# Expert blocks of the MoE stage reordered across groups, with the output scatter-adds counted on two semaphores and two kept in flight

A Trainium2 kernel in raw Bass, reviewed for correctness before it was run.

## The reference

~~~python
import jax, jax.numpy as jnp
from jax import lax
import numpy as np
D_MODEL = 1024
BATCH = 1
SEQ = 1024
DEPTH = 1
DEC_BATCH = 8
DEC_SEQ = 1
PAST_LEN = 8192
PAGE_SIZE = 128
EPS = 1e-6
POOL_GROUPS = 4
POOL_IN = D_MODEL // 2
POOL_GC = POOL_IN // POOL_GROUPS
POOL_OUT_GC = D_MODEL // POOL_GROUPS
POOL_WINDOWS = (2, 4, 8, 16)
POOL_HIST = max(POOL_WINDOWS) - 1
RET_HEADS = 4
RET_DK = D_MODEL // 8
RET_DV = D_MODEL // RET_HEADS
RET_CHUNK = 128
ROPE_BASE = 10000.0
N_GROUPS = 4
EXPERTS_PER_GROUP = 8
N_EXPERTS = N_GROUPS * EXPERTS_PER_GROUP
TOP_K_EXPERT = 2
D_EXPERT = D_MODEL // 4
MOE_BLOCK = 128
QK_W = RET_HEADS * RET_DK
V_W = RET_HEADS * RET_DV
IN_SPLITS = (POOL_IN, POOL_IN + QK_W, POOL_IN + 2 * QK_W, POOL_IN + 2 * QK_W + V_W, POOL_IN + 2 * QK_W + V_W + D_MODEL)
IN_WIDTH = POOL_IN + 2 * QK_W + V_W + 2 * D_MODEL
kernel_name = 'hybrid_pool_retention_hmoe_step'
def rmsnorm(x, g):
    xf = x.astype(jnp.float32)
    inv = lax.rsqrt(jnp.mean(xf * xf, axis=-1, keepdims=True) + EPS)
    return (xf * inv * g.astype(jnp.float32)).astype(x.dtype)
def rotary(x, pos):
    half = x.shape[-1] // 2
    freqs = ROPE_BASE ** (-jnp.arange(half, dtype=jnp.float32) / half)
    ang = pos[:, None] * freqs[None, :]
    cos = jnp.cos(ang)[None, :, None, :]
    sin = jnp.sin(ang)[None, :, None, :]
    x1, x2 = x[..., :half], x[..., half:]
    return jnp.concatenate([x1 * cos - x2 * sin, x1 * sin + x2 * cos], axis=-1)
def pool_mixer(u, hist, hist_valid, w_pool, pool_scale):
    B, L, _ = u.shape
    full = jnp.concatenate([hist.astype(u.dtype), u], axis=1)
    valid = jnp.concatenate([hist_valid.astype(jnp.float32), jnp.ones((L,), jnp.float32)])
    cs = jnp.pad(jnp.cumsum(full.astype(jnp.float32), axis=1), ((0, 0), (1, 0), (0, 0)))
    cv = jnp.pad(jnp.cumsum(valid), (1, 0))
    hi = POOL_HIST + 1
    groups = []
    for g, w in enumerate(POOL_WINDOWS):
        sl = slice(g * POOL_GC, (g + 1) * POOL_GC)
        s = cs[:, hi:hi + L, sl] - cs[:, hi - w:hi - w + L, sl]
        n = cv[hi:hi + L] - cv[hi - w:hi - w + L]
        groups.append(s / n[None, :, None] - u[:, :, sl].astype(jnp.float32))
    pooled = jnp.stack(groups, axis=2)
    out = jnp.einsum('blgc,gcd->blgd', pooled, w_pool.astype(jnp.float32)).reshape(B, L, D_MODEL)
    out = out * pool_scale.astype(jnp.float32)
    new_hist = full[:, -POOL_HIST:]
    return out, new_hist
def retention(q, k, v, s0):
    B, L, H, _ = q.shape
    C = RET_CHUNK if L % RET_CHUNK == 0 else L
    n = L // C
    log_g = jnp.log(1.0 - jnp.exp2(-5.0 - jnp.arange(H, dtype=jnp.float32)))
    i = jnp.arange(C, dtype=jnp.float32)
    diff = i[:, None] - i[None, :]
    dmask = jnp.where(diff >= 0, jnp.exp(jnp.maximum(diff, 0.0)[None] * log_g[:, None, None]), 0.0)
    xi = jnp.exp((i[:, None] + 1.0) * log_g[None, :])
    zeta = jnp.exp((C - 1.0 - i)[:, None] * log_g[None, :])
    g_chunk = jnp.exp(C * log_g)
    def to_chunks(a):
        return jnp.moveaxis(a.reshape((B, n, C) + a.shape[2:]), 1, 0)
    def step(s, qkv):
        qc, kc, vc = qkv
        scores = jnp.einsum('bihk,bjhk->bhij', qc, kc) * dmask[None]
        o = (jnp.einsum('bhij,bjhv->bihv', scores, vc)
             + jnp.einsum('bihk,bhkv->bihv', qc, s) * xi[None, :, :, None])
        s = g_chunk[None, :, None, None] * s + jnp.einsum('bjhk,bjhv->bhkv', kc * zeta[None, :, :, None], vc)
        return s, o
    s_new, o = lax.scan(step, s0, (to_chunks(q), to_chunks(k), to_chunks(v)))
    o = jnp.moveaxis(o, 0, 1).reshape(B, L, H, v.shape[-1])
    return o, s_new
def head_group_norm(o, gain):
    B, L, H, DV = o.shape
    mu = jnp.mean(o, axis=-1, keepdims=True)
    var = jnp.mean(jnp.square(o - mu), axis=-1, keepdims=True)
    o = (o - mu) * lax.rsqrt(var + EPS)
    return o.reshape(B, L, H * DV) * gain.astype(jnp.float32)
def hier_moe(h, w_grp, w_exp, w1, w3, w2):
    T, D = h.shape
    logits_g = jnp.einsum('td,dg->tg', h, w_grp).astype(jnp.float32)
    p_grp = jax.nn.softmax(logits_g, axis=-1)
    g_idx = jnp.argmax(logits_g, axis=-1)
    p_g = jnp.take_along_axis(p_grp, g_idx[:, None], axis=1)[:, 0]
    logits_e = jnp.einsum('td,dge->tge', h, w_exp).astype(jnp.float32)
    le = jnp.take_along_axis(logits_e, g_idx[:, None, None], axis=1)[:, 0]
    top_v, top_i = lax.top_k(le, TOP_K_EXPERT)
    p_e = jax.nn.softmax(top_v, axis=-1)
    expert = g_idx[:, None] * EXPERTS_PER_GROUP + top_i
    weight = p_g[:, None] * p_e
    A = T * TOP_K_EXPERT
    a_exp = expert.reshape(A).astype(jnp.int32)
    a_w = weight.reshape(A)
    a_tok = jnp.repeat(jnp.arange(T, dtype=jnp.int32), TOP_K_EXPERT)
    order = jnp.argsort(a_exp)
    s_exp, s_tok, s_w = a_exp[order], a_tok[order], a_w[order]
    counts = jnp.bincount(a_exp, length=N_EXPERTS)
    padded = ((counts + MOE_BLOCK - 1) // MOE_BLOCK) * MOE_BLOCK
    pad_end = jnp.cumsum(padded)
    pad_start = pad_end - padded
    start = jnp.cumsum(counts) - counts
    slot = pad_start[s_exp] + (jnp.arange(A, dtype=jnp.int32) - start[s_exp])
    n_blocks = -(-A // MOE_BLOCK) + N_EXPERTS
    n_slots = n_blocks * MOE_BLOCK
    slot_tok = jnp.zeros((n_slots,), jnp.int32).at[slot].set(s_tok)
    slot_w = jnp.zeros((n_slots,), jnp.float32).at[slot].set(s_w)
    block_exp = jnp.minimum(jnp.searchsorted(pad_end, jnp.arange(n_blocks) * MOE_BLOCK, side='right'), N_EXPERTS - 1)
    def run_block(args):
        tok, w, e = args
        xb = h[tok]
        a = jax.nn.silu(xb @ w1[e]) * (xb @ w3[e])
        return ((a @ w2[e]).astype(jnp.float32) * w[:, None]).astype(h.dtype)
    out_blocks = lax.map(run_block, (slot_tok.reshape(n_blocks, MOE_BLOCK), slot_w.reshape(n_blocks, MOE_BLOCK), block_exp))
    return jax.ops.segment_sum(out_blocks.reshape(n_slots, D), slot_tok, num_segments=T)
def layer(x, pool_hist, pool_valid, ret_state, pos0, g_mix, w_in, w_pool, pool_scale, ret_gn, w_out, g_ffn, w_grp, w_exp, w1, w3, w2):
    B, L, _ = x.shape
    h = rmsnorm(x, g_mix)
    z = h @ w_in
    u, q, k, v, ga, gb = jnp.split(z, IN_SPLITS, axis=-1)
    pool_out, new_hist = pool_mixer(u, pool_hist, pool_valid, w_pool, pool_scale)
    pos = (pos0 + jnp.arange(L)).astype(jnp.float32)
    qf = rotary(q.astype(jnp.float32).reshape(B, L, RET_HEADS, RET_DK), pos)
    kf = rotary(k.astype(jnp.float32).reshape(B, L, RET_HEADS, RET_DK), pos) * (RET_DK ** -0.5)
    vf = v.astype(jnp.float32).reshape(B, L, RET_HEADS, RET_DV)
    ret, s_new = retention(qf, kf, vf, ret_state.astype(jnp.float32))
    ret_out = head_group_norm(ret, ret_gn)
    mixed = (jax.nn.sigmoid(ga.astype(jnp.float32)) * pool_out
             + jax.nn.sigmoid(gb.astype(jnp.float32)) * ret_out).astype(x.dtype)
    x = x + mixed @ w_out
    h2 = rmsnorm(x, g_ffn).reshape(B * L, D_MODEL)
    x = x + hier_moe(h2, w_grp, w_exp, w1, w3, w2).reshape(B, L, D_MODEL)
    return x, new_hist, s_new
def setup_inputs(seed: int = 0) -> dict:
    key = jax.random.key(seed)
    ks = jax.random.split(key, 18)
    def nrm(k, shape, scale):
        return jax.random.normal(k, shape, jnp.float32) * scale
    return {
        'x_prompt': nrm(ks[0], (BATCH, SEQ, D_MODEL), 1.0),
        'x_sample': nrm(ks[1], (DEC_BATCH, DEC_SEQ, D_MODEL), 1.0),
        'state_pool': nrm(ks[2], (DEPTH, DEC_BATCH, POOL_HIST, POOL_IN), 1.0),
        'state_ret': nrm(ks[3], (DEPTH, DEC_BATCH, RET_HEADS, RET_DK, RET_DV), 0.5),
        'g_mix': 1.0 + nrm(ks[4], (DEPTH, D_MODEL), 0.05),
        'w_in': nrm(ks[5], (DEPTH, D_MODEL, IN_WIDTH), D_MODEL ** -0.5),
        'w_pool': nrm(ks[6], (DEPTH, POOL_GROUPS, POOL_GC, POOL_OUT_GC), POOL_GC ** -0.5),
        'pool_scale': 1.0 + nrm(ks[7], (DEPTH, D_MODEL), 0.1),
        'ret_gn': 1.0 + nrm(ks[8], (DEPTH, D_MODEL), 0.05),
        'w_out': nrm(ks[9], (DEPTH, D_MODEL, D_MODEL), D_MODEL ** -0.5),
        'g_ffn': 1.0 + nrm(ks[10], (DEPTH, D_MODEL), 0.05),
        'w_grp': nrm(ks[11], (DEPTH, D_MODEL, N_GROUPS), D_MODEL ** -0.5),
        'w_exp': nrm(ks[12], (DEPTH, D_MODEL, N_GROUPS, EXPERTS_PER_GROUP), D_MODEL ** -0.5),
        'w1': nrm(ks[13], (DEPTH, N_EXPERTS, D_MODEL, D_EXPERT), D_MODEL ** -0.5),
        'w3': nrm(ks[14], (DEPTH, N_EXPERTS, D_MODEL, D_EXPERT), D_MODEL ** -0.5),
        'w2': nrm(ks[15], (DEPTH, N_EXPERTS, D_EXPERT, D_MODEL), D_EXPERT ** -0.5),
        'g_final': 1.0 + nrm(ks[16], (D_MODEL,), 0.05),
    }
def reference(x_prompt, x_sample, state_pool, state_ret, g_mix, w_in, w_pool, pool_scale, ret_gn, w_out, g_ffn, w_grp, w_exp, w1, w3, w2, g_final):
    bp = x_prompt.shape[0]
    yp, ys = x_prompt, x_sample
    pool_p, ret_p, pool_s, ret_s = [], [], [], []
    for l in range(DEPTH):
        params = (g_mix[l], w_in[l], w_pool[l], pool_scale[l], ret_gn[l], w_out[l], g_ffn[l], w_grp[l], w_exp[l], w1[l], w3[l], w2[l])
        yp, hp, sp = layer(yp, jnp.zeros((bp, POOL_HIST, POOL_IN), yp.dtype), jnp.zeros((POOL_HIST,), jnp.float32),
                           jnp.zeros((bp, RET_HEADS, RET_DK, RET_DV), jnp.float32), 0, *params)
        ys, hs, ss = layer(ys, state_pool[l], jnp.ones((POOL_HIST,), jnp.float32), state_ret[l], PAST_LEN, *params)
        pool_p.append(hp)
        ret_p.append(sp)
        pool_s.append(hs)
        ret_s.append(ss)
    y_prompt = rmsnorm(yp, g_final)
    y_sample = rmsnorm(ys, g_final)
    new_pool_prompt = jnp.stack(pool_p, axis=0)
    new_ret_prompt = jnp.stack(ret_p, axis=0)
    new_pool_sample = jnp.stack(pool_s, axis=0)
    new_ret_sample = jnp.stack(ret_s, axis=0)
    return (y_prompt, y_sample, new_pool_prompt, new_ret_prompt, new_pool_sample, new_ret_sample)
_drawn_inputs = setup_inputs
def setup_inputs(seed=0):
    import zlib
    import numpy as np
    out = dict(_drawn_inputs(seed))
    spreads = {}
    factors = {}
    for name, (base, spread) in spreads.items():
        noise = np.random.default_rng([zlib.crc32(name.encode()), seed]).standard_normal(out[name].shape)
        drawn = base * np.exp(spread * noise) if base else spread * noise
        out[name] = __import__('jax').numpy.asarray(drawn.astype(out[name].dtype))
    for name, factor in factors.items():
        out[name] = (out[name] * factor).astype(out[name].dtype)
    return out
~~~

## The kernel before

This version passed the check below.

Parts that the change does not touch are left out, as marked.

~~~python
from contextlib import ExitStack
import numpy as np
import concourse.bass as bass
from concourse import mybir
F32 = mybir.dt.float32
F32R = mybir.dt.float32r
BF16 = mybir.dt.bfloat16
I32 = mybir.dt.int32
U32 = mybir.dt.uint32
ALU = mybir.AluOpType
ACT = mybir.ActivationFunctionType
AX = mybir.AxisListType.X
P = 128
D = 1024
KT = D // P
SEQ, NB, NTOK = 1024, 8, 1032
NT = 9
CH = SEQ // P
TC = NTOK // 3
H = 4
DV = 256
EPS = 1e-6
HIST = 15
SPAN = HIST + SEQ + 16 * NB
LAST = NTOK - P
Q3 = 96
NE, EPG, FE = 32, 8, 256
SPILL = 16
NBLK = NE + SPILL
SLOTS = 4
MAGIC = float(0x5F3759DF)
PAST = 8192
HCW = 2 * P + 16 + 8
HSTEP = 20
HS = 120 + HSTEP * KT
# ... lines 36 to 76 left out
IDENT, BEFORE, ONES, PLACE = 0, P, 2 * P, 3 * P
REV = 4 * P
THR = REV + 8
PAIR = THR + 8
LIVE = PAIR + 2 * NT
TILE = LIVE + 2 * NT
QMASK = TILE + 2 * NT
KMASK = QMASK + NB * 32
IOTA = KMASK + NB
MISC = IOTA + SPILL + 4
# ... lines 87 to 95 left out
class Steps:
    def __init__(self, eng, sem, carrier=None):
        self.eng, self.sem, self.carrier, self.base, self.n = eng, sem, carrier, 0, 0
    def do(self, ins):
# ... lines 100 to 102 left out
        if self.carrier is not None:
            self.eng.sem_inc(self.carrier, 1)
    def round_(self, start, index, per):
        self.base, self.n = start + index * per, 0
def newton_rsqrt(steps, eng, half, y, t, rounds=3):
# ... lines 108 to 113 left out
NEWTON = 5
def rsqrt_columns(steps, eng, mean, root, half, y, t):
    eng.tensor_scalar(half, mean, -0.5, -0.5 * EPS, ALU.mult, ALU.add)
    steps.do(eng.reciprocal(y, root))
# ... lines 118 to 123 left out
def step_kernel(nc, x_prompt, x_sample, state_pool, state_ret, g_mix, w_in, w_pool, pool_scale, ret_gn,
# ... lines 125 to 130 left out
    mixed_d = nc.dram_tensor("mixed_d", [NTOK, D], F32).ap()
    h2_d = nc.dram_tensor("h2_d", [NTOK, D], F32).ap()
    sum_d = nc.dram_tensor("sum_d", [NTOK, D], F32).ap()
    with ExitStack() as ctx:
        def sem(name):
            return ctx.enter_context(nc.semaphore(name))
        banks = [ctx.enter_context(nc.psum_tensor(f"bank{i}", [P, 512], F32)) for i in range(8)]
        base = -(-nc.sbuf_base // 32) * 32
        size = (nc.sbuf_top - base) // 32 * 32
        ctx.enter_context(nc.sbuf_tensor("arena", [P, size // 4], F32))
# ... lines 141 to 268 left out
        SS, MS, RS = 0, 9, 18
        HX, TX = 27, 36
        STAT, MEAN, VAR, GUESS, HALF, TMP, NOW, GCOL, EPSC, GFCOL = 48, 54, 55, 56, 57, 58, 60, 72, 80, 84
        LOGIT, TABLE, TOTAL = 0, 128, 320
        GROUP = 3 * P
        FIRST = [(j, tc) for tc in range(3) for j in range(3)]
        def group_cols(g):
            return slice(g * GROUP, min((g + 1) * GROUP, NTOK))
        def root_of_means(act, a, b):
            return act.activation(small[:, MS + a:MS + b], small[:, SS + a:SS + b], ACT.Sqrt,
                                  bias=small[:, EPSC:EPSC + 1])
        def turned(g, k):
# ... lines 281 to 299 left out
        wo_in = [sem(f"w_out_in{k}") for k in range(3, KT)]
        mi_in = [sem(f"mixed_in{i}") for i in range(2)]
        xr_in = [sem(f"x_again_in{i}") for i in range(2)]
        h2_out = [sem(f"h2_out{i}") for i in range(2)]
        x2_out = sem("x2_out")
        route_in = sem("router_weights_in")
        w13_in = [sem(f"w13_in{i}") for i in range(SLOTS)]
        w2_in = [sem(f"w2_in{i}") for i in range(SLOTS)]
        xg_in = [sem(f"xg_in{i}") for i in range(SLOTS)]
        sum_out = sem("sum_out")
        y_out = sem("y_out")
        mix_out = [sem(f"mixed_out{i}") for i in range(2)]
        by_pe = {n: sem(n) for n in (
            "xt_mm", "g_col_mm", "uqk_mm", "g_mm", "v_mm", "kt_mm", "sc_mm", "o_mm", "kv_mm", "skv_mm", "so_mm",
            "ht_mm", "ut_mm", "ct_mm", "w_mm", "wo_used", "t2_mm", "gf_mm", "l_mm", "count_mm", "list_mm",
            "spill_mm", "xt2_mm",
            "at_mm", "up_used", "down_used")}
        by_act = {n: sem(n) for n in (
            "sq_done", "h_hi", "w_hi", "u_ev", "hist_ev", "ut_ev", "kz_ev", "v_ev", "sig_done",
# ... lines 319 to 321 left out
        by_dve = {n: sem(n) for n in (
            "zeroed", "normed", "g_col", "now_ready", "h_lo", "w_lo", "qk_ev", "wp_ready", "pool_ready", "scm_done", "qx_done",
            "state_new", "rstd_done", "o_used", "on_ready", "pg_ready", "kblk_done", "gates_sum", "s_upd",
            "m_lo", "x2_done", "h2_done", "h2b_ev", "wr_done", "exp_ready", "chosen_done", "before_done",
            "hot_done", "routed", "spill_known", "spill_hot", "spill_built", "up_lo", "down_lo", "xT_lo_ev", "a_done", "aT_lo_ev", "slot_w",
            "y_done")}
        by_pool = {n: sem(n) for n in (
            "sgn_done", "sum_done", "icol_done",
            "parts_ready")}
        by_sp = {n: sem(n) for n in ("head_stored",)}
        S = {**by_pe, **by_act, **by_dve, **by_pool, **by_sp}
        steps_dve, steps_f, steps_front = sem("steps_dve"), sem("steps_f"), sem("steps_front")
        steps_c, steps_spill = sem("steps_c"), sem("steps_spill")
        carrier = {n: sem(f"carry_{n}") for n in ("pool", "sp", "dve")}
        def begin(eng, own):
            for s in own.values():
                eng.sem_inc(s, 1)
        def after(n):
            return max(n, 0) + 1 if isinstance(n, int) else n + 1
        def carried(eng, who):
            eng.sem_inc(carrier[who], 1)
        block = ctx.enter_context(nc.Block())
# ... lines 344 to 355 left out
        def slot_count(h, q):
            return 16 * (6 * h + q // 3 + 1 - 4 * (0 if isinstance(h, int) and h == 0 else 1))
        def is_first(t, n):
            return isinstance(t, int) and t < n
        def row_tile(buf, t):
            return buf[:, t, :] if isinstance(t, int) else buf[:, bass.ds(t, 1), :].rearrange("p a n -> p (a n)")
# ... lines 362 to 386 left out
        def of_expert(w, e):
            return w[0, e] if isinstance(e, int) else w[0, bass.ds(e, 1)].rearrange("a d f -> (a d) f")
        def up_weights(sp, e, s):
            for j, w in enumerate((w1, w3)):
                sp.dma_start(w13[s][:, j, :, :].rearrange("p k f -> p (k f)"),
                             of_expert(w, e).rearrange("(p k) f -> p (k f)", p=P)).then_inc(w13_in[s], 16)
        def down_weights(sp, e, s):
            sp.dma_start(w2t[s][:, :, :].rearrange("p i n -> p (i n)"),
                         of_expert(w2, e).rearrange("(p i) n -> p (i n)", p=P)).then_inc(w2_in[s], 16)
        ROUND = 2 * SLOTS
        ROUNDS = (NE - 1) // ROUND
        def blocks(eng, step):
            for s in range(ROUND):
                step(s, s, 0)
            with eng.Fori(1, ROUNDS) as g:
                for s in range(ROUND):
                    step(ROUND * g + s, s, g)
            for s in range(NE - ROUND * ROUNDS):
                step(ROUND * ROUNDS + s, s, ROUNDS)
        def uses(s, g):
            return 2 * g + s // SLOTS + 1
        MAIN_USES = [len(range(s, NE, SLOTS)) for s in range(SLOTS)]
        UPS, DOWNS = KT // 2, 2
        def up_piece(s, q):
            two = slice(2 * q, 2 * q + 2)
            return w13[s][:, :, two, :], w13_hi[:, two, :, :].rearrange("p k j f -> p j k f"), w13_lo[s][:, :, two, :]
        def down_piece(s, q):
            at = (slice(None), slice(None), slice(q * 512, (q + 1) * 512))
            return w2t[s][at], w2_hi[:, 2 * q:2 * q + 2, :], w2_lo[s][at]
        def spilled(eng, step, build=None):
            eng.wait_ge(S["spill_known"], after(1))
            many = eng.value_load(spill[0:1, 2 * SPILL:2 * SPILL + 1], min_val=0, max_val=SPILL)
            with eng.If(many > 0):
                if build is not None:
                    build()
                eng.wait_ge(S["spill_built"], after(1))
# ... lines 423 to 428 left out
        ORDER = [CH] + list(range(CH))
# ... lines 430 to 433 left out
        NORM_GROUPS = ((0, 3), (3, 6), (6, 8), (8, 9))
        TAIL = [step for g, (a, b) in enumerate(NORM_GROUPS)
# ... lines 436 to 438 left out
        def load_mixed(sp, t):
# ... lines 440 to 443 left out
            if t == CH:
                sp.dma_start(mi[s][0:NB, :], mixed_d[SEQ:NTOK, :]).then_inc(mi_in[s], 16)
            else:
                sp.dma_start(mi[s][:, :], mixed_d[t * P:(t + 1) * P, :]).then_inc(mi_in[s], 16)
# ... lines 448 to 455 left out
        def first_loads_c(sp, i):
            if i == 0:
                sp.wait_ge(S["v_mm"], after(9 * H))
                load_mixed(sp, 0)
                load_wout_rest(sp)
            elif i == 1:
                sp.wait_ge(S["qk_ev"], after(6 * H))
                load_x(sp, 0)
                load_mixed(sp, 1)
            elif i == 3:
                load_mixed(sp, 2)
                load_x(sp, 1)
        def stage_c_sp(sp):
# ... lines 469 to 478 left out
            def weights(b, s, g):
                if is_first(b, 2):
                    sp.wait_ge(S["wo_used"], after(b + 1))
                elif is_first(b, 3):
                    sp.wait_ge(S["w_mm"], after(NT))
                elif is_first(b, 4):
                    sp.wait_ge(S["h2_done"], after(NT))
                    sp.wait_ge(x2_out, 16 * NT)
                    sp.wait_ge(xg_in[0], 16)
                else:
                    sp.wait_ge(S["up_used"], after(KT * (b - SLOTS + 1)))
                    if not isinstance(b, int):
                        carried(sp, "sp")
                up_weights(sp, b, s % SLOTS)
                if is_first(b, 1):
                    return
                if not is_first(b, SLOTS + 1):
                    sp.wait_ge(S["down_used"], after(4 * (b - SLOTS)))
                    if not isinstance(b, int):
                        carried(sp, "sp")
                down_weights(sp, b - 1, (s - 1) % SLOTS)
            sp.dma_start(gfin_b[:, :], g_final.unsqueeze(0).to_broadcast([P, D])).then_inc(gains_in, 16)
            blocks(sp, weights)
            sp.wait_ge(S["down_used"], after(4 * (NE - SLOTS)))
            down_weights(sp, NE - 1, (NE - 1) % SLOTS)
            def more(b, i):
                sp.wait_ge(S["down_used"], after(4 * b))
                carried(sp, "sp")
                e = sp.value_load(spill[0:1, bass.ds(i + SPILL, 1)], min_val=0, max_val=NE - 1)
                up_weights(sp, e, 0)
                down_weights(sp, e, 0)
            spilled(sp, more)
            sp.wait_ge(S["parts_ready"], after(1))
            for n, t in enumerate(ORDER):
# ... lines 513 to 520 left out
        def stage_c_act(act):
# ... lines 522 to 536 left out
            def mean(t):
                act.wait_ge(S["x2_done"], after(2 * t + 2))
                act.wait_ge(S["sq2_done"], after(t))
                act.activation(junk_c[:, :], x2[:, t, :], ACT.Square, scale=D ** -0.5,
                               accum_out=small[:, SS + t:SS + t + 1]).then_inc(S["sq2_done"], 1)
                act.wait_ge(S["sq2_done"], after(t + 1))
                root_of_means(act, t, t + 1).then_inc(S["root2_done"], 1)
# ... lines 544 to 553 left out
            def up_high(b, s, g, q):
                if q == 0:
                    act.wait_ge(w13_in[s % SLOTS], 32 * uses(s, g))
                if not is_first(b, 1):
                    act.wait_ge(S["up_used"], after(KT * (b - 1) + 2 * q + 2))
                whole_w, hi, _ = up_piece(s % SLOTS, q)
                act.activation(hi, whole_w, ACT.Copy).then_inc(S["up_hi"], 1)
            def down_high(b, slot, used, q):
# ... lines 562 to 565 left out
                act.activation(hi, whole_w, ACT.Copy).then_inc(S["down_hi"], 1)
            def x_high(b, s2):
                for n in range(2):
                    act.wait_ge(S["xt2_mm"], after(2 * b + n + 1))
                    if n == 0:
                        act.wait_ge(S["up_used"], after(KT * (b - 1)))
                    act.activation(xT[s2][0][:, 4 * n:4 * n + 4, :].rearrange("p k n -> p (k n)"), banks[n][:, :],
                                   ACT.Copy).then_inc(S["xT_hi_ev"], 1)
            def sigmoid(b, s2):
                act.wait_ge(S["up_used"], after(KT * (b + 1)))
                act.wait_ge(S["a_done"], after(b - 1))
                act.activation(sig[s2][:, :], banks[2 + s2][:, 0:FE], ACT.Silu).then_inc(S["sig2_done"], 1)
            def a_high(b, s2):
                act.wait_ge(S["at_mm"], after(b + 1))
                act.wait_ge(S["down_used"], after(4 * (b - 1)))
                act.activation(aT[s2][0][:, :, :].rearrange("p i n -> p (i n)"), banks[4][:, 0:2 * P], ACT.Copy)\
                    .then_inc(S["aT_hi_ev"], 1)
            def y_out_of_psum(b, s2):
                if is_first(b, 1):
                    act.wait_ge(S["slot_w"], after(1))
                end = isinstance(b, int) and b == NE - 1
                if not end:
                    act.wait_ge(S["down_used"], after(4 * (b + 1)))
                for n in range(2):
                    if end:
                        act.wait_ge(S["down_used"], after(4 * b + 2 * n + 2))
                    act.activation(yb[s2][:, n * 512:(n + 1) * 512], banks[5 + n][:, :], ACT.Identity,
                                   scale=slot_w[:, bass.ds(b, 1)]).then_inc(S["y_ev"], 1)
            def y_stored(b):
                if not is_first(b, 2):
                    act.wait_ge(sum_out, 16 * (b - 1))
            def step_m(b, s, g):
                if isinstance(b, int) and b == NE - 1:
                    y_stored(b - 1)
                    y_out_of_psum(b - 1, (s - 1) % 2)
                    down_high(b, s % SLOTS, uses(s, g), 0)
                    sigmoid(b, s % 2)
                    down_high(b, s % SLOTS, uses(s, g), 1)
                    a_high(b, s % 2)
                    return
                for q in range(3):
                    up_high(b + 1, s + 1, g, q)
                sigmoid(b, s % 2)
                x_high(b + 1, (s + 1) % 2)
                for q in range(3, UPS):
                    up_high(b + 1, s + 1, g, q)
                if not is_first(b, 1):
                    y_stored(b - 1)
                    y_out_of_psum(b - 1, (s - 1) % 2)
                a_high(b, s % 2)
                for q in range(DOWNS):
                    down_high(b, s % SLOTS, uses(s, g), q)
            act.wait_ge(S["w_mm"], after(NT))
            for q in range(UPS):
                up_high(0, 0, 0, q)
            act.wait_ge(S["exp_ready"], after(1))
            act.activation(e4[:, :, :], e4[:, :, :], ACT.Exp).then_inc(S["exp_done"], 1)
            act.activation(vec[:, 6, :], vec[:, 5, :], ACT.Exp).then_inc(S["exp_done"], 1)
            act.activation(small[:, EPSC + 1:EPSC + 2], small[:, EPSC:EPSC + 1], ACT.Silu)
            x_high(0, 0)
            blocks(act, step_m)
            y_stored(NE - 1)
            y_out_of_psum(NE - 1, (NE - 1) % 2)
            def more(b, i):
                act.wait_ge(w13_in[0], 32 * (MAIN_USES[0] + i + 1))
                for q in range(UPS):
                    act.wait_ge(S["up_used"], after(KT * (b - 1) + 2 * q + 2))
                    whole_w, hi, _ = up_piece(0, q)
                    act.activation(hi, whole_w, ACT.Copy).then_inc(S["up_hi"], 1)
                x_high(b, 0)
                sigmoid(b, 0)
                a_high(b, 0)
                for q in range(DOWNS):
                    down_high(b, 0, MAIN_USES[0] + i + 1, q)
                act.wait_ge(sum_out, 16 * b)
                y_out_of_psum(b, 0)
            spilled(act, more)
            act.activation(small[:, EPSC + 1:EPSC + 2], small[:, EPSC:EPSC + 1], ACT.Sqrt)
            for n in range(NT):
                r = rows_of(n)
                act.wait_ge(rows_in[n], 48 if n == CH else 32)
                act.wait_ge(S["sq3_done"], after(n))
                act.activation(junk_f[r, :], x2[r, ORDER[n], :], ACT.Square, scale=D ** -0.5,
                               accum_out=small[r, SS + n:SS + n + 1]).then_inc(S["sq3_done"], 1)
                for a, b in NORM_GROUPS:
                    if b == n + 1:
                        act.wait_ge(S["sq3_done"], after(b))
                        root_of_means(act, a, b).then_inc(S["root3_done"], 1)
        def three(pe, out, lhs, rhs, first, last):
            pe.matmul(out, lhs[0], rhs[0], start=first, stop=False)
            pe.matmul(out, lhs[0], rhs[1], start=False, stop=False)
            return pe.matmul(out, lhs[1], rhs[0], start=False, stop=last)
        def stage_c_pe(pe, last_samples):
            pe.wait_ge(S["sig_done"], after(9 * H))
# ... lines 660 to 669 left out
            def out_product(t, ks):
# ... lines 671 to 674 left out
                for k in ks:
                    if t == 0:
                        pe.wait_ge(S["w_lo"], after(WOUT0 + (2 * k + 2 if k < 3 else 4 + k)))
                    for xi, wi in ((0, 0), (0, 1), (1, 0)):
                        for n in range(2):
                            mm = pe.matmul(banks[4 - 2 * s + n][:, :], mT[s][xi][:, k, :],
                                           wo[k][wi][:, n * 512:(n + 1) * 512], start=(k == 0 and xi + wi == 0),
                                           stop=(k == KT - 1 and xi == 1))
                    if t == CH and k in (2, 5):
                        mm.then_inc(S["wo_used"], 1)
                if ks[-1] == KT - 1:
# ... lines 686 to 771 left out
            def x_over(b, slot, used):
                pe.wait_ge(xg_in[slot], 16 * used)
                view = xg[slot][:, :].rearrange("p (d k) -> p k d", k=KT)
                for n in range(2):
# ... lines 776 to 778 left out
                    mm.then_inc(S["xt2_mm"], 1)
            def up(b, slot, s2, ks=range(KT)):
                pe.wait_ge(S["a_done"], after(b - 1))
                out = banks[2 + s2][:, :].rearrange("p (j f) -> p j f", j=2)
                for k in ks:
# ... lines 784 to 789 left out
                    mm.then_inc(S["up_used"], 1)
            def a_over(b, s2):
                pe.wait_ge(S["a_done"], after(b + 1))
                pe.wait_ge(S["aT_lo_ev"], after(b))
# ... lines 794 to 796 left out
                mm.then_inc(S["at_mm"], 1)
            def down(b, slot, s2):
                pe.wait_ge(S["aT_lo_ev"], after(b + 1))
                pe.wait_ge(S["y_ev"], after(2 * b))
# ... lines 801 to 845 left out
        def stage_c_dve(dve):
# ... lines 847 to 918 left out
            def places(t):
# ... lines 920 to 922 left out
                do(dve.tensor_tensor(tmp_pos[:, :, :], chosen[:, 2 * t:2 * t + 2, :],
                                     banks[7][:, at:at + NE].unsqueeze(1).to_broadcast([P, 2, NE]), ALU.mult))
                do(dve.tensor_reduce(pos[:, 2 * t:2 * t + 2], tmp_pos[:, :, :], AX, ALU.add))
                dve.tensor_scalar(slot_hot[:, t, 0, :], place, pos[:, 2 * t:2 * t + 1], None, ALU.is_equal)
                dve.tensor_scalar(slot_hot[:, t, 1, :], place, pos[:, 2 * t + 1:2 * t + 2], None, ALU.is_equal)\
# ... lines 928 to 946 left out
                    norm(t - 1)
                    picks(t - 1)
                    places(t - 1)
                add_x(t)
            x2_second_half(CH)
            norm(CH)
            picks(CH)
            places(CH)
            dve.wait_ge(S["list_mm"], after(1))
            do(dve.tensor_scalar(idx_pair[:, 0:NE], banks[2][:, 0:NE], 4096.0, None, ALU.add))
            do(dve.tensor_scalar(idx_tok[:, 0:NE], idx_pair[:, 0:NE], 1, None, ALU.logical_shift_right))
            dve.sem_inc(S["routed"], 1)
            do(parts(CH))
            rs_all = small[:, RS:RS + NT]
            do(dve.tensor_tensor(vec[:, 5, :], vec[:, 4, :], vec[:, 3, :], ALU.subtract))
            dve.tensor_tensor(e4[:, :, :], e4[:, :, :], along(rs_all, 4), ALU.mult)
            do(dve.tensor_tensor(vec[:, 5, :], vec[:, 5, :], rs_all, ALU.mult))
            dve.sem_inc(S["exp_ready"], 1)
            def pair_weights():
                total, pg, e12 = vec[:, 2, :], vec[:, 7, :], vec[:, 6, :]
                dve.wait_ge(S["exp_done"], after(2))
                dve.tensor_reduce(pg, e4[:, :, :], AX, ALU.add)
                do(dve.tensor_scalar(total, e12, 1.0, None, ALU.add))
                dve.reciprocal(pg, pg)
# ... lines 971 to 979 left out
                do(dve.tensor_tensor(w_rest[:, :], flat, high, ALU.subtract))
                do(dve.tensor_copy(b0, w_rest[:, :]))
                do(dve.tensor_copy(mid, b0))
                do(dve.tensor_tensor(low, w_rest[:, :], mid, ALU.subtract))
                dve.tensor_tensor(w_planes[:, :, :, :], chosen[:, :, :].unsqueeze(2).to_broadcast([P, 2 * NT, 3, NE]),
                                  w_split[:, :, :].unsqueeze(3).to_broadcast([P, 2 * NT, 3, NE]), ALU.mult)\
                    .then_inc(S["hot_done"], 1)
            def slot_weights():
                dve.wait_ge(S["list_mm"], after(2))
                dve.tensor_reduce(slot_w[:, 0:NE], banks[7][:, 0:3 * NE].rearrange("p (a e) -> p e a", a=3), AX, ALU.add)\
                    .then_inc(S["slot_w"], 1)
            def up_low(b, slot, q):
                dve.wait_ge(S["up_hi"], after(UPS * b + q + 1))
                whole_w, hi, lo = up_piece(slot, q)
                dve.tensor_tensor(lo, whole_w, hi, ALU.subtract).then_inc(S["up_lo"], 1)
            def down_low(b, slot, q):
                dve.wait_ge(S["down_hi"], after(DOWNS * b + q + 1))
                whole_w, hi, lo = down_piece(slot, q)
                dve.tensor_tensor(lo, whole_w, hi, ALU.subtract).then_inc(S["down_lo"], 1)
            def x_low(b, s2):
                for n in range(2):
                    dve.wait_ge(S["xT_hi_ev"], after(2 * b + n + 1))
                    hi, lo = (t[:, 4 * n:4 * n + 4, :].rearrange("p k n -> p (k n)") for t in xT[s2])
                    dve.tensor_tensor(lo, banks[n][:, :], hi, ALU.subtract).then_inc(S["xT_lo_ev"], 1)
            def gate(b, s2):
                dve.wait_ge(S["sig2_done"], after(b + 1))
                dve.wait_ge(S["at_mm"], after(b - 1))
                dve.tensor_tensor(aa[s2][:, :], banks[2 + s2][:, FE:2 * FE], sig[s2][:, :], ALU.mult)\
                    .then_inc(S["a_done"], 1)
            def a_low(b, s2):
                dve.wait_ge(S["aT_hi_ev"], after(b + 1))
                hi, lo = (t[:, :, :].rearrange("p i n -> p (i n)") for t in aT[s2])
                dve.tensor_tensor(lo, banks[4][:, 0:2 * P], hi, ALU.subtract).then_inc(S["aT_lo_ev"], 1)
            def step_m(b, s, g):
                if isinstance(b, int) and b == NE - 1:
                    down_low(b, s % SLOTS, 0)
                    gate(b, s % 2)
# ... lines 1017 to 1021 left out
                gate(b, s % 2)
                if is_first(b, 1):
                    slot_weights()
                x_low(b + 1, (s + 1) % 2)
# ... lines 1026 to 1035 left out
            blocks(dve, step_m)
            st = Steps(dve, steps_spill)
            dve.wait_ge(S["down_used"], after(4 * (NE - 1)))
            dve.wait_ge(S["count_mm"], after(NT + 1))
# ... lines 1040 to 1044 left out
            def spill_list():
# ... lines 1046 to 1050 left out
                st.do(dve.tensor_tensor(ov_t8[:, :, :], along(pos[:, :], 8), thr.unsqueeze(1).to_broadcast([P, 2 * NT, 8]),
                                        ALU.is_ge))
                st.do(dve.tensor_reduce(q, ov_t8[:, :, :], AX, ALU.add))
                st.do(dve.scalar_tensor_tensor(out=rem, in0=q, scalar=-128.0, in1=pos[:, :], op0=ALU.mult, op1=ALU.add))
                st.do(dve.tensor_tensor(ov_hot[:, :, :], place.unsqueeze(1).to_broadcast([P, 2 * NT, P]), along(rem, P),
                                        ALU.is_equal))
                st.do(dve.tensor_tensor(ov_tmp[:, :, :], chosen[:, :, :], ovstart.unsqueeze(1).to_broadcast([P, 2 * NT, NE]),
                                        ALU.mult))
                st.do(dve.tensor_reduce(blk, ov_tmp[:, :, :], AX, ALU.add))
                st.do(dve.tensor_tensor(blk, blk, q, ALU.add))
                st.do(dve.tensor_scalar(q, q, 1.0, None, ALU.min))
# ... lines 1062 to 1072 left out
                st.do(dve.tensor_tensor(ov_w[:, :, :], ovend.unsqueeze(1).to_broadcast([P, SPILL, NE]),
                                        along(iota[:, 0:SPILL], NE), ALU.is_le))
                st.do(dve.tensor_reduce(ov, ov_w[:, :, :], AX, ALU.add) if NE == SPILL else
                      dve.tensor_reduce(ov[:, 0:SPILL], ov_w[:, :, :], AX, ALU.add))
                st.do(dve.tensor_scalar(spill[:, SPILL:2 * SPILL], ov[:, 0:SPILL], NE - 1.0, None, ALU.min))
                st.do(dve.tensor_scalar(spill[:, 0:SPILL], iota[:, 0:SPILL], ovend[:, NE - 1:NE], None, ALU.is_lt))
                dve.wait_ge(S["spill_mm"], after(1))
                gap, pair = ov_vec[:, 0, 0:SPILL], ov_vec[:, 7, 0:SPILL]
                st.do(dve.tensor_reduce(slot_w[:, NE:NBLK], banks[0][:, 3 * SPILL:6 * SPILL]
                                        .rearrange("p (a e) -> p e a", a=3), AX, ALU.add))
                st.do(dve.tensor_scalar(gap, banks[0][:, 0:SPILL], -4096.0, 4096.0, ALU.mult, ALU.add))
                st.do(dve.tensor_scalar(pair, banks[0][:, 2 * SPILL:3 * SPILL], 2.0 * P, None, ALU.mult))
                st.do(dve.tensor_tensor(pair, pair, banks[0][:, SPILL:2 * SPILL], ALU.add))
                st.do(dve.tensor_tensor(idx_pair[:, NE:NBLK], gap, pair, ALU.add))
                st.do(dve.tensor_scalar(idx_tok[:, NE:NBLK], idx_pair[:, NE:NBLK], 1, None, ALU.logical_shift_right))
                dve.sem_inc(S["spill_built"], 1)
            def more(b, i):
                for q in range(UPS):
                    up_low(b, 0, q)
                x_low(b, 0)
                gate(b, 0)
                a_low(b, 0)
                for q in range(DOWNS):
                    down_low(b, 0, q)
            spilled(dve, more, spill_list)
            many = Steps(dve, steps_f)
            def scale_rows(n):
                r, t = rows_of(n), ORDER[n]
                for half in halves_of(n):
                    dve.scalar_tensor_tensor(out=x2[r, t, half], in0=x2[r, t, half], scalar=small[r, RS + n:RS + n + 1],
                                             in1=gfin_b[r, half], op0=ALU.mult, op1=ALU.mult)\
                        .then_inc(S["y_done"], 1)
            dve.wait_ge(gains_in, 32)
            for kind, n in TAIL:
                if kind == "norm":
                    a, b = NORM_GROUPS[n]
                    dve.wait_ge(S["root3_done"], after(n + 1))
                    many.do(rsqrt_columns(many, dve, *(small[:, at + a:at + b] for at in (SS, MS, HX, RS, TX))))
                else:
                    scale_rows(n)
        def stage_c_pool(pool):
            for t in range(NT):
                s = t % 2
                pool.wait_ge(S["h2_done"], after(t + 1))
                if t == CH:
                    pool.dma_start(h2_d[SEQ:NTOK, :], h2[s][0:NB, :]).then_inc(h2_out[s], 16)
                    pool.dma_start(sum_d[SEQ:NTOK, :], x2[0:NB, t, :]).then_inc(x2_out, 16)
                else:
                    pool.dma_start(h2_d[t * P:(t + 1) * P, :], h2[s][:, :]).then_inc(h2_out[s], 16)
# ... lines 1122 to 1125 left out
            pool.wait_ge(S["routed"], after(1))
            def gather(b, slot, used, index):
                if not is_first(b, SLOTS):
                    pool.wait_ge(xg_in[slot], 16 * (used - 1))
                    carried(pool, "pool")
                    pool.wait_ge(S["xt2_mm"], after(2 * (b - SLOTS + 1)))
                    carried(pool, "pool")
                elif is_first(b, SLOTS) and slot == SLOTS - 1:
                    pool.wait_ge(x2_out, 16 * NT)
                if is_first(b, SLOTS):
                    index = idx_tok[:, b:b + 1]
                else:
                    pool.tensor_copy(index, idx_tok[:, bass.ds(b, 1)]).then_inc(S["icol_done"], 1)
                    pool.wait_ge(S["icol_done"], after(b - SLOTS + 1))
                    carried(pool, "pool")
                pool.indirect_dma_start(
                    out=xg[slot][:, :], out_offset=None, in_=h2_d,
                    in_offset=bass.IndirectOffsetOnAxis(ap=index, axis=0),
                    bounds_check=NTOK - 1, oob_is_err=False).then_inc(xg_in[slot], 16)
            def scatter(b, s2, index):
                if is_first(b, 1):
                    pool.wait_ge(x2_out, 16 * NT)
                else:
                    pool.wait_ge(sum_out, 16 * b)
                    carried(pool, "pool")
                pool.wait_ge(S["y_ev"], after(2 * b + 2))
                carried(pool, "pool")
                if is_first(b, SLOTS):
                    index = idx_tok[:, b:b + 1]
                pool.indirect_dma_start(
                    out=sum_d, out_offset=bass.IndirectOffsetOnAxis(ap=index, axis=0),
                    in_=yb[s2][:, :], in_offset=None,
                    bounds_check=NTOK - 1, oob_is_err=False, compute_op=ALU.add).then_inc(sum_out, 16)
            def step_m(b, s, g):
                gather(b, s % SLOTS, uses(s, g), icol[s][:, :])
                if not is_first(b, SLOTS):
                    scatter(b - SLOTS, (s - SLOTS) % 2, icol[(s - SLOTS) % ROUND][:, :])
            blocks(pool, step_m)
            for b in range(NE - SLOTS, NE):
                scatter(b, b % 2, icol[b % ROUND][:, :])
            def more(b, i):
                pool.wait_ge(S["xt2_mm"], after(2 * b))
                carried(pool, "pool")
                pool.wait_ge(sum_out, 16 * b)
                carried(pool, "pool")
                gather(b, 0, MAIN_USES[0] + i + 1, icol[0][:, :])
                scatter(b, 0, icol[0][:, :])
                pool.wait_ge(sum_out, 16 * (b + 1))
                carried(pool, "pool")
            spilled(pool, more)
            pool.wait_ge(sum_out, 16 * NE)
            pool.sem_inc(S["parts_ready"], 1)
        @block.sync
        def _(sp):
            begin(sp, by_sp)
            def load_tile(t):
                sp.dma_start(xall[:, t, :], x_p[t * P:(t + 1) * P, :]).then_inc(rows_in[t], 16)
            load_tile(0)
            sp.dma_start(misc[:, 0:P], c_misc[:, 0:P]).then_inc(const_in[0], 16)
            sp.dma_start(gmix[0:KT, :], g_mix[0].rearrange("(k p) -> k p", p=P)).then_inc(const_in[0], 16)
# ... lines 1186 to 1210 left out
            def store_states(h, g):
                sp.wait_ge(S["s_upd"], after(4 * h + g + 1))
                carried(sp, "sp")
                sp.dma_start(states(ret_s, h, g), sst[g % 2][:, :, :]).then_inc(ss_out[g % 2], 16)
            def load_states(h, g):
                if g >= 2:
                    sp.wait_ge(S["so_mm"], after(4 * h + g - 1))
                    carried(sp, "sp")
                    sp.wait_ge(ss_out[g % 2], 32 * h + 16)
                    carried(sp, "sp")
                sp.dma_start(sst[g % 2][:, :, :], states(state_ret, h, g)).then_inc(ss_in[g % 2], 16)
            def tail(h, between):
# ... lines 1223 to 1298 left out
        def _(act):
            begin(act, by_act)
            act.wait_ge(S["zeroed"], after(1))
            act.activation(small[:, TX:TX + 1], small[:, SS:SS + 1], ACT.Sqrt).then_inc(S["sq_done"], 1)
            def square(t):
                act.wait_ge(rows_in[t], 32 if t == CH else 16)
                act.wait_ge(S["sq_done"], after(t + 1))
                act.activation(junk_a[:, :], xall[:, t, :], ACT.Square, scale=D ** -0.5,
                               accum_out=small[:, SS + t:SS + t + 1]).then_inc(S["sq_done"], 1)
            def high_group(g, ks):
                at = group_cols(g)
# ... lines 1310 to 1860 left out
_INS = ['x_prompt', 'x_sample', 'state_pool', 'state_ret', 'g_mix', 'w_in', 'w_pool', 'pool_scale', 'ret_gn',
        'w_out', 'g_ffn', 'w_grp', 'w_exp', 'w1', 'w3', 'w2', 'g_final']
_OUTS = [(1, SEQ, D), (NB, 1, D), (1, 1, HIST, 512), (1, 1, H, P, DV), (1, NB, HIST, 512), (1, NB, H, P, DV)]
def kernel(**inputs):
# ... lines 1865 to 1874 left out
    for name, a in arrays.items():
        args.append(nc.dram_tensor(name, a.shape, _mybir.dt.from_np(a.dtype), kind="ExternalInput").ap())
    for i, shape in enumerate(_OUTS):
        args.append(nc.dram_tensor(f"out_{i}_dram", shape, _mybir.dt.float32, kind="ExternalOutput").ap())
# ... lines 1879 to 1882 left out
~~~

## The change

The serial chain of scatter-adds into `sum_d` should become two chains, so that one block's accumulate can overlap the previous one. Since a token picks experts from one group only, blocks are visited group by group in turn (`expert_of`), so neighbouring blocks touch different tokens. Index lists and slot weights are permuted into the same block order, and each parity of blocks gets its own `sum_out` semaphore. The separate `steps_f` semaphore is dropped and the final norm uses the stage's own step counter.

~~~diff
--- before.py
+++ after.py
@@ -305,9 +305,9 @@
         route_in = sem("router_weights_in")
         w13_in = [sem(f"w13_in{i}") for i in range(SLOTS)]
         w2_in = [sem(f"w2_in{i}") for i in range(SLOTS)]
         xg_in = [sem(f"xg_in{i}") for i in range(SLOTS)]
-        sum_out = sem("sum_out")
+        sum_out = [sem(f"sum_out{i}") for i in range(2)]
         y_out = sem("y_out")
         mix_out = [sem(f"mixed_out{i}") for i in range(2)]
         by_pe = {n: sem(n) for n in (
             "xt_mm", "g_col_mm", "uqk_mm", "g_mm", "v_mm", "kt_mm", "sc_mm", "o_mm", "kv_mm", "skv_mm", "so_mm",
@@ -329,9 +329,9 @@
             "sgn_done", "sum_done", "icol_done",
             "parts_ready")}
         by_sp = {n: sem(n) for n in ("head_stored",)}
         S = {**by_pe, **by_act, **by_dve, **by_pool, **by_sp}
-        steps_dve, steps_f, steps_front = sem("steps_dve"), sem("steps_f"), sem("steps_front")
+        steps_dve, steps_front = sem("steps_dve"), sem("steps_front")
         steps_c, steps_spill = sem("steps_c"), sem("steps_spill")
         carrier = {n: sem(f"carry_{n}") for n in ("pool", "sp", "dve")}
         def begin(eng, own):
             for s in own.values():
@@ -404,8 +404,12 @@
             for s in range(NE - ROUND * ROUNDS):
                 step(ROUND * ROUNDS + s, s, ROUNDS)
         def uses(s, g):
             return 2 * g + s // SLOTS + 1
+        def expert_of(s, g):
+            return 8 * (s % 4) + 2 * g + s // 4
+        def sums_before(eng, s, g):
+            eng.wait_ge(sum_out[s % 2], 16 * (ROUND // 2 * g + s // 2))
         MAIN_USES = [len(range(s, NE, SLOTS)) for s in range(SLOTS)]
         UPS, DOWNS = KT // 2, 2
         def up_piece(s, q):
             two = slice(2 * q, 2 * q + 2)
@@ -488,20 +492,20 @@
                 else:
                     sp.wait_ge(S["up_used"], after(KT * (b - SLOTS + 1)))
                     if not isinstance(b, int):
                         carried(sp, "sp")
-                up_weights(sp, b, s % SLOTS)
+                up_weights(sp, expert_of(s, g), s % SLOTS)
                 if is_first(b, 1):
                     return
                 if not is_first(b, SLOTS + 1):
                     sp.wait_ge(S["down_used"], after(4 * (b - SLOTS)))
                     if not isinstance(b, int):
                         carried(sp, "sp")
-                down_weights(sp, b - 1, (s - 1) % SLOTS)
+                down_weights(sp, expert_of((s - 1) % ROUND, g - (s == 0)), (s - 1) % SLOTS)
             sp.dma_start(gfin_b[:, :], g_final.unsqueeze(0).to_broadcast([P, D])).then_inc(gains_in, 16)
             blocks(sp, weights)
             sp.wait_ge(S["down_used"], after(4 * (NE - SLOTS)))
-            down_weights(sp, NE - 1, (NE - 1) % SLOTS)
+            down_weights(sp, expert_of((NE - 1) % ROUND, ROUNDS), (NE - 1) % SLOTS)
             def more(b, i):
                 sp.wait_ge(S["down_used"], after(4 * b))
                 carried(sp, "sp")
                 e = sp.value_load(spill[0:1, bass.ds(i + SPILL, 1)], min_val=0, max_val=NE - 1)
@@ -590,14 +594,14 @@
                     if end:
                         act.wait_ge(S["down_used"], after(4 * b + 2 * n + 2))
                     act.activation(yb[s2][:, n * 512:(n + 1) * 512], banks[5 + n][:, :], ACT.Identity,
                                    scale=slot_w[:, bass.ds(b, 1)]).then_inc(S["y_ev"], 1)
-            def y_stored(b):
+            def y_stored(b, s, g):
                 if not is_first(b, 2):
-                    act.wait_ge(sum_out, 16 * (b - 1))
+                    sums_before(act, s, g)
             def step_m(b, s, g):
                 if isinstance(b, int) and b == NE - 1:
-                    y_stored(b - 1)
+                    y_stored(b - 1, s - 1, g)
                     y_out_of_psum(b - 1, (s - 1) % 2)
                     down_high(b, s % SLOTS, uses(s, g), 0)
                     sigmoid(b, s % 2)
                     down_high(b, s % SLOTS, uses(s, g), 1)
@@ -609,9 +613,9 @@
                 x_high(b + 1, (s + 1) % 2)
                 for q in range(3, UPS):
                     up_high(b + 1, s + 1, g, q)
                 if not is_first(b, 1):
-                    y_stored(b - 1)
+                    y_stored(b - 1, s - 1, g)
                     y_out_of_psum(b - 1, (s - 1) % 2)
                 a_high(b, s % 2)
                 for q in range(DOWNS):
                     down_high(b, s % SLOTS, uses(s, g), q)
@@ -623,9 +627,9 @@
             act.activation(vec[:, 6, :], vec[:, 5, :], ACT.Exp).then_inc(S["exp_done"], 1)
             act.activation(small[:, EPSC + 1:EPSC + 2], small[:, EPSC:EPSC + 1], ACT.Silu)
             x_high(0, 0)
             blocks(act, step_m)
-            y_stored(NE - 1)
+            y_stored(NE - 1, NE - 1 - ROUND * ROUNDS, ROUNDS)
             y_out_of_psum(NE - 1, (NE - 1) % 2)
             def more(b, i):
                 act.wait_ge(w13_in[0], 32 * (MAIN_USES[0] + i + 1))
                 for q in range(UPS):
@@ -636,9 +640,10 @@
                 sigmoid(b, 0)
                 a_high(b, 0)
                 for q in range(DOWNS):
                     down_high(b, 0, MAIN_USES[0] + i + 1, q)
-                act.wait_ge(sum_out, 16 * b)
+                act.wait_ge(sum_out[0], 16 * (b - NE // 2))
+                act.wait_ge(sum_out[1], 8 * NE)
                 y_out_of_psum(b, 0)
             spilled(act, more)
             act.activation(small[:, EPSC + 1:EPSC + 2], small[:, EPSC:EPSC + 1], ACT.Sqrt)
             for n in range(NT):
@@ -952,9 +957,10 @@
             norm(CH)
             picks(CH)
             places(CH)
             dve.wait_ge(S["list_mm"], after(1))
-            do(dve.tensor_scalar(idx_pair[:, 0:NE], banks[2][:, 0:NE], 4096.0, None, ALU.add))
+            do(dve.tensor_scalar(idx_pair[:, 0:NE].rearrange("p (e g) -> p e g", g=4),
+                                 banks[2][:, 0:NE].rearrange("p (g e) -> p e g", g=4), 4096.0, None, ALU.add))
             do(dve.tensor_scalar(idx_tok[:, 0:NE], idx_pair[:, 0:NE], 1, None, ALU.logical_shift_right))
             dve.sem_inc(S["routed"], 1)
             do(parts(CH))
             rs_all = small[:, RS:RS + NT]
@@ -985,9 +991,10 @@
                                   w_split[:, :, :].unsqueeze(3).to_broadcast([P, 2 * NT, 3, NE]), ALU.mult)\
                     .then_inc(S["hot_done"], 1)
             def slot_weights():
                 dve.wait_ge(S["list_mm"], after(2))
-                dve.tensor_reduce(slot_w[:, 0:NE], banks[7][:, 0:3 * NE].rearrange("p (a e) -> p e a", a=3), AX, ALU.add)\
+                dve.tensor_reduce(slot_w[:, 0:NE].rearrange("p (e g) -> p e g", g=4),
+                                  banks[7][:, 0:3 * NE].rearrange("p (a g e) -> p e g a", a=3, g=4), AX, ALU.add)\
                     .then_inc(S["slot_w"], 1)
             def up_low(b, slot, q):
                 dve.wait_ge(S["up_hi"], after(UPS * b + q + 1))
                 whole_w, hi, lo = up_piece(slot, q)
@@ -1094,9 +1101,8 @@
                 a_low(b, 0)
                 for q in range(DOWNS):
                     down_low(b, 0, q)
             spilled(dve, more, spill_list)
-            many = Steps(dve, steps_f)
             def scale_rows(n):
                 r, t = rows_of(n), ORDER[n]
                 for half in halves_of(n):
                     dve.scalar_tensor_tensor(out=x2[r, t, half], in0=x2[r, t, half], scalar=small[r, RS + n:RS + n + 1],
@@ -1106,9 +1112,9 @@
             for kind, n in TAIL:
                 if kind == "norm":
                     a, b = NORM_GROUPS[n]
                     dve.wait_ge(S["root3_done"], after(n + 1))
-                    many.do(rsqrt_columns(many, dve, *(small[:, at + a:at + b] for at in (SS, MS, HX, RS, TX))))
+                    do(rsqrt_columns(steps, dve, *(small[:, at + a:at + b] for at in (SS, MS, HX, RS, TX))))
                 else:
                     scale_rows(n)
         def stage_c_pool(pool):
             for t in range(NT):
@@ -1141,40 +1147,44 @@
                 pool.indirect_dma_start(
                     out=xg[slot][:, :], out_offset=None, in_=h2_d,
                     in_offset=bass.IndirectOffsetOnAxis(ap=index, axis=0),
                     bounds_check=NTOK - 1, oob_is_err=False).then_inc(xg_in[slot], 16)
-            def scatter(b, s2, index):
+            def scatter(b, s, g, index):
+                s2 = s % 2
                 if is_first(b, 1):
                     pool.wait_ge(x2_out, 16 * NT)
-                else:
-                    pool.wait_ge(sum_out, 16 * b)
+                elif not is_first(b, 2) and g is not None:
+                    sums_before(pool, s, g)
                     carried(pool, "pool")
                 pool.wait_ge(S["y_ev"], after(2 * b + 2))
                 carried(pool, "pool")
                 if is_first(b, SLOTS):
                     index = idx_tok[:, b:b + 1]
                 pool.indirect_dma_start(
                     out=sum_d, out_offset=bass.IndirectOffsetOnAxis(ap=index, axis=0),
                     in_=yb[s2][:, :], in_offset=None,
-                    bounds_check=NTOK - 1, oob_is_err=False, compute_op=ALU.add).then_inc(sum_out, 16)
+                    bounds_check=NTOK - 1, oob_is_err=False, compute_op=ALU.add).then_inc(sum_out[s2], 16)
             def step_m(b, s, g):
                 gather(b, s % SLOTS, uses(s, g), icol[s][:, :])
                 if not is_first(b, SLOTS):
-                    scatter(b - SLOTS, (s - SLOTS) % 2, icol[(s - SLOTS) % ROUND][:, :])
+                    scatter(b - SLOTS, s - SLOTS, g, icol[(s - SLOTS) % ROUND][:, :])
             blocks(pool, step_m)
             for b in range(NE - SLOTS, NE):
-                scatter(b, b % 2, icol[b % ROUND][:, :])
+                scatter(b, b - ROUND * ROUNDS, ROUNDS, icol[b % ROUND][:, :])
             def more(b, i):
                 pool.wait_ge(S["xt2_mm"], after(2 * b))
                 carried(pool, "pool")
-                pool.wait_ge(sum_out, 16 * b)
+                pool.wait_ge(sum_out[0], 16 * (b - NE // 2))
+                carried(pool, "pool")
+                pool.wait_ge(sum_out[1], 8 * NE)
                 carried(pool, "pool")
                 gather(b, 0, MAIN_USES[0] + i + 1, icol[0][:, :])
-                scatter(b, 0, icol[0][:, :])
-                pool.wait_ge(sum_out, 16 * (b + 1))
+                scatter(b, 0, None, icol[0][:, :])
+                pool.wait_ge(sum_out[0], 16 * (b - NE // 2 + 1))
                 carried(pool, "pool")
             spilled(pool, more)
-            pool.wait_ge(sum_out, 16 * NE)
+            for i in range(2):
+                pool.wait_ge(sum_out[i], 8 * NE)
             pool.sem_inc(S["parts_ready"], 1)
         @block.sync
         def _(sp):
             begin(sp, by_sp)
~~~

## The check

The check is the build for the chip, then a run in the instruction-level simulator with its race detector on. The run must end, and the outputs must be finite and agree with the reference within bounds. The ways it can end:

A. it passes
B. a data race: two accesses to the same memory (SBUF, PSUM or DRAM) that nothing orders, a PSUM bank conflict among them
C. a semaphore race: a wait that different increments can meet, or an increment or clear that is not ordered with a wait and can change what the wait sees
D. deadlock or hang: instructions wait on each other for ever, whether the build finds the cycle, the simulator stops, or the run times out
E. NaN or inf turns up in an output or on the way
F. wrong values: finite, but they differ from the reference by more than the check allows
G. a read of memory that was never written or still holds another tile's data, or an access out of bounds
H. the build refuses the kernel: no space, an operand or instruction that the hardware rules do not allow, or a check of the builder such as low-precision accumulation
I. the chip stops the program with an error

## The review, before the run

**Rows of `sum_d` (least trusted).** Scatter b waits only for earlier blocks of its own parity, so b and b-1 can be in flight together, both read-modify-writing `sum_d`. The Trainium skill's "DMA: Bandwidth & Descriptors" says an accumulating DMA loses additions when another access hits the same bytes in between. Safety therefore rests on disjoint rows.
- Block p = 8g+s runs expert `8 * (s % 4) + 2 * g + s // 4`, so its group is p % 4.
- Neighbours always differ in group, including 7→8 (group 3→0). A token has one group, so their rows are disjoint.
- Blocks p and p-4 share a group and are ordered through their parity.
- Empty slots become 4096, shifted to 2048. That is above `NTOK - 1`, so they are dropped.

What remains is how finely the race detector sees `out=sum_d`. By the rows actually addressed it is clean; by the whole tensor, scatters 0 and 1 already conflict.

**Permutation.**
- Position p = 4e+g must hold expert 8g+e. `idx_pair` is written as `(e g)` from `(g e)`, which matches.
- `slot_w` is written as `(e g)` from `(a g e)` permuted to `p e g a`. It reduces the innermost three planes, with out [P,8,4] and in [P,8,4,3].
- Up weights use `expert_of(s, g)`. Down weights use position b-1: at s=0 this is `expert_of(7, g-1)`, and the tail is `expert_of(7, 3)` = 31.
- Spill blocks keep true expert numbers from `spill` and their own columns from NE up, so they are unaffected.

**Counts.** ROUNDS = 3 covers blocks 0–7, the loop g = 1..2, then 24–31. `sums_before` waits for 16·(4g + s//2), which is 16 times the earlier blocks of that parity.
- Negative s in the pool's lagged call: s=-4, g=1 gives 32 on `sum_out[0]`, for blocks 0 and 2. s=-3, g=1 gives 32 on `sum_out[1]`, for blocks 1 and 3. Both are right.
- ACT with s-1=-1 gives 4g-1, the odd blocks before 8g-1.
- Last: block 31 waits 240 on the odd semaphore.
- Totals are 256 each, matching `8 * NE`. Spill block 32+i waits 256+16i on `sum_out[0]`, then 16 more after its scatter.

**Semaphore races.** Each `sum_out[i]` has at most one DMA in flight, because the pool waits for b-2 before issuing b. ACT's wait for b precedes its `y_ev`, which scatter b needs, so no later increment can satisfy an earlier wait.

**Buffers reused.**
- `yb[s2]` is rewritten for b only after the same-parity count includes b-2.
- `icol[s]` is rewritten at b+8. By then the pool has issued scatter b+2, which waited for scatter b.
- Scatter 1 has no sum wait, but the pool already waited for `x2_out` in program order.
- `parts_ready` follows waits on both semaphores, so the final reads of `sum_d` come after every add.

**Progress.** `y_ev` still feeds the scatter, and ACT still waits for block b-2's scatter. The new waits are weaker than the old ones, so no new cycle appears.

**Build.**
- One semaphore is added and one removed.
- `g - (s == 0)` subtracts a bool from a loop value, which acts as an integer.
- Integer-plus-loop-value sums already occur in `MAIN_USES[0] + i + 1`.
- Three free dimensions already occur in `w_planes`.
- `steps` must be the stage's step object behind `do`. That line is not shown, but the spill's use of `st` instead suggests the name is taken.

**Tail norm.** No step on the stage counter is visible inside the loop or the conditional, which has its own `steps_spill`. Its static count should stay valid.

**Numerics.** Each token's two experts still add in ascending order. Stale rows in `xg` are finite as before and are dropped on scatter.

The one suspicion no line closes is detector granularity. The simulator must resolve the indices to run the DMA, which favours row-level tracking.

A 66%, B 23%, C 2%, D 2%, E 1%, F 2%, G 1%, H 2%, I 1%.

Forecast: A.

## The result

The version passed the check. It also gave the right result on a Trainium2 chip.

## Why

**Two accumulates on `sum_d`.** Among the main blocks, the sum wait of scatter p now covers only earlier blocks of its own parity. Scatter 1 has no sum wait and can be issued while scatter 0 is in flight. From block 2 on, each scatter waits for scatter p-2, so at most p-1 and p overlap.

Correctness rests on disjoint rows. `8 * (s % 4) + 2 * g + s // 4` with p = 8g + s gives expert 8·(p % 4) + p // 4. The group is p % 4, so neighbours always differ in group, including across the trip boundary (block 7 is expert 25, block 8 is expert 2). The reference gives a token one `g_idx` and picks both experts inside that group, so p-1 and p share no token.

Blocks of one group lie four apart and therefore have the same parity. When both of a token's adds lie in main blocks, one semaphore orders them, in ascending expert order as before. A spill block adds last and waits on both semaphores. Empty slots carry 4096, shifted to 2048, and the bounds check drops them.

Keeping the old order would have broken this. Experts 0 and 1 share a group, a token may choose both, and its row would have two unordered accumulates. The Trainium skill's "DMA: Bandwidth & Descriptors" says an addition can be lost that way.

**Counts.** `16 * (ROUND // 2 * g + s // 2)` is 16 times the number of earlier blocks of the same parity.
- Pool, s = -4, g = 1, block 4: 32, for blocks 0 and 2.
- Pool, s = -3, g = 1, block 5: 32, for blocks 1 and 3.
- Pool, s = -4, g = 3, block 20: 160, for ten even blocks.
- ACT, s = -1, block 8g-1: 16·(4g-1), on `sum_out[1]`.
- Block 31: 240.

Python's floor division and modulo make the negative cases right. Truncating division would have given 16·(4 - 1) = 48 for s = -3, g = 1, where only 32 can have arrived. The pool would have waited for the very scatter it was about to issue.

**One semaphore per parity.** Each `sum_out[i]` has at most one DMA in flight, so a multiple of 16 means those scatters have landed. With two in flight on a single count, increments of the later one could have met a wait meant for the earlier.

**Permutation.** Position 4e+g must hold expert 8g+e in four places: `idx_pair`, `slot_w`, the up weights and the down weights. All four agree. The down weights lag one block, and `g - (s == 0)` supplies the earlier trip. Block 7 needs expert 25, and a plain `g` would have loaded expert 27 at g = 1, giving wrong values. Spill blocks use true expert numbers and their own columns from `NE` on.

**Buffers and the end.** Among the main blocks, ACT rewrites `yb[s2]` only after the same-parity count includes block b-2, and `icol[s]` is rewritten eight blocks later, after a scatter that waited for its last reader. The main blocks total 256 on each semaphore. `parts_ready` follows waits for both, and spill block 32+i first waits for 256+16i and 256.

**Not settled.** The pass does not show whether the detector compares rows, or whether two scatters overlapped in the simulated run. The definitions of `steps` and `do` are in lines left out. That the tail norm's use of them is sound is shown by the runs, not by the printed lines. The old expert order with two scatters in flight was not run.

## On a chip

A simulator pass leaves open whether two overlapping accumulates on one queue lose additions under the chip's own timing; the skill page on DMA says nothing holds the bytes between read and write, so safety rests on the rows being disjoint, which follows from the code and the reference. The chip run shown gave the right result, though it does not show how often two scatters overlapped.

## The review in hindsight

The forecast was right. The deciding step was "Neighbours always differ in group, including 7→8 (group 3→0). A token has one group, so their rows are disjoint." Together with the bound of two scatters in flight, it closed the new unordered access to `sum_d`.

The negative-index counts for the lagged pool call were worked out with numbers and hold, and so does the `(e g)` mapping.

The doubt left standing, "The one suspicion no line closes is detector granularity", was fairly stated. The check raised no race for scatters 0 and 1, which nothing orders, but the pass alone does not say which property of the detector was responsible.

For `steps`, the review inferred from the name `st`; its definition is in lines left out, so the run settled that point. The line that a token's two experts add in ascending order holds for main blocks; a spilled one is added last, as before.

## What to carry to other kernels

When a serial chain of accumulating DMAs is split so that two may be in flight, prove that the pairs which can overlap touch disjoint rows, and check the pair that spans a loop boundary. Give each chain its own semaphore, and work out its wait formula for the negative indices of lagged stages. When the block order changes, follow the same permutation through index lists, weights and scale columns, including any load that runs one block behind.
